# A change to a kernel

A Trainium2 kernel in Tile for eight cores. Each change is traced through the code before it is run; then its result is given, and at the end why.

## The inputs

From the reference program:

~~~python
D_MODEL = 2048
BATCH = 1
SEQ = 256
DEPTH = 1
N_MEM = 256
ATT_HEAD_DIM = 128
ATT_WIDTH = D_MODEL // 2
ATT_HEADS = ATT_WIDTH // ATT_HEAD_DIM
MOBA_BLOCK = 256
MOBA_TOPK = 3
Q_CHUNK = 64
SGU_WIDTH = D_MODEL // 2
SGU_CHUNK = 128
SGU_GROUP_DIM = 128
SGU_GROUPS = SGU_WIDTH // SGU_GROUP_DIM
MEM_HEADS = 4
MEM_WIDTH = D_MODEL // 2
MEM_HEAD_DIM = MEM_WIDTH // MEM_HEADS
N_BRANCH = 3
DN_ALPHA = (2 * DEPTH) ** 0.25
DN_BETA = (8 * DEPTH) ** -0.25
LN_EPS = 1e-5
IN_WIDTHS = (ATT_WIDTH, ATT_WIDTH, ATT_WIDTH, ATT_WIDTH,
             SGU_WIDTH, SGU_WIDTH, SGU_WIDTH,
             MEM_WIDTH, MEM_WIDTH,
             N_BRANCH * D_MODEL)
kernel_name = 'moba_gmlp_memxattn_gated_hybrid'
_first_inputs = setup_float32
_narrow_inputs = setup_float32
~~~

The reference program's inputs, by name, type and shape, before any split over the cores:

~~~text
x: bfloat16 [1, 256, 2048]
mem: bfloat16 [1, 256, 2048]
w_in: bfloat16 [2048, 15360]
w_mem_k: bfloat16 [2048, 1024]
w_mem_v: bfloat16 [2048, 1024]
w_s: bfloat16 [8, 128, 128]
b_s: bfloat16 [8, 128]
ln_v_g: bfloat16 [1024]
ln_v_b: bfloat16 [1024]
w_branch_attn: bfloat16 [1024, 2048]
w_branch_sgu: bfloat16 [1024, 2048]
w_branch_mem: bfloat16 [1024, 2048]
w_out: bfloat16 [2048, 2048]
ln_g: bfloat16 [2048]
ln_b: bfloat16 [2048]
~~~

## The kernel

This version passes the check below.

~~~python
from contextlib import ExitStack
from concourse import mybir
import concourse.bass as bass
from concourse.libnrt import PhysicalAddress, get_dma_mask_from_physical, logical_to_physical_core_id
AF = mybir.ActivationFunctionType
ALU = mybir.AluOpType
AX = mybir.AxisListType
BF = mybir.dt.bfloat16
F32 = mybir.dt.float32
C8 = ("core_a", "core_b", "hbm")
ALPHA = 2.0 ** 0.25
EPS = 1e-5
WBUFS = 8
INFLIGHT = 3
def input_shard_spec():
    return {
        "mem": (None, None, C8),
        "w_mem_k": (None, C8),
        "w_mem_v": (None, C8),
        "w_s": (C8, None, None),
        "b_s": (C8, None),
        "ln_v_g": (C8,),
        "ln_v_b": (C8,),
        "w_branch_attn": (None, C8),
        "w_branch_sgu": (None, C8),
        "w_branch_mem": (None, C8),
        "w_out": (None, C8),
        "ln_g": (C8,),
        "ln_b": (C8,),
    }
def _route(arm, to_rank):
    base = arm.logical - arm.logical % 8
    dst = logical_to_physical_core_id(base + to_rank, arm.node_id_4, trn_type="TRN2")
    return PhysicalAddress.from_phys(dst), get_dma_mask_from_physical(arm.pa.phys, dst)
def _take(mask, n, taken=0):
    picked = [e for e in range(16) if (mask & ~taken) >> e & 1][:n]
    assert len(picked) == n
    return sum(1 << e for e in picked)
def kernel(tc, ins, outs):
    nc = tc.nc
    V, S, G, T = nc.vector, nc.scalar, nc.gpsimd, nc.tensor
    groups = [list(range(8))]
    out = outs[0]
    with (
        tc.sbuf_pool(name="per", bufs=1) as P,
        tc.tile_pool(name="wring", bufs=WBUFS) as WR,
        tc.tile_pool(name="work", bufs=2) as W,
        tc.psum_pool(name="ps", bufs=7) as PS,
        tc.psum_pool(name="pst", bufs=1) as PST,
        ExitStack() as es,
    ):
        def ptile(shape, dt, name):
            return P.tile(shape, dt, name=name)
        memT = ptile([128, 8, 2, 256], BF, "memT")
        Qp = ptile([128, 2, 256], BF, "Qp")
        Kp = ptile([128, 2, 256], BF, "Kp")
        D0 = ptile([128, 2, 2, 128], BF, "D0")
        D1 = ptile([128, 2, 256], BF, "D1")
        D2 = ptile([128, 2, 256], BF, "D2")
        D3 = ptile([128, 2, 256], BF, "D3")
        vst_all = ptile([128, 8, 2, 6], F32, "vst_all")
        Yb = [ptile([128, 8, 256], BF, f"Yall{i}") for i in range(3)]
        Mall = [[ptile([128, 8, 128], BF, f"Mall{i}{c}") for c in range(2)] for i in range(2)]
        zst_all = [ptile([128, 8, 6], F32, f"zst_all{i}") for i in range(2)]
        Fall = [ptile([128, 8, 256], BF, f"Fall{i}") for i in range(2)]
        ident = ptile([128, 128], BF, "ident")
        G.memset(ident[:], 0.0)
        G.affine_select(out=ident[:], in_=ident[:], compare_op=ALU.not_equal, fill=1.0, base=0,
                        pattern=[[-1, 128]], channel_multiplier=1)
        ET = mybir.EngineType
        es.enter_context(tc.manual_schedule(engines={ET.PE, ET.DVE, ET.Activation, ET.Pool, ET.SP}))
        warm = PST.tile([128, 128], BF, name="warm", tag="pst")
        for _ in range(16):
            T.transpose(warm[:], ident[:], ident[:])
        x2 = ins["x"][0]
        w_in = ins["w_in"]
        xn = ptile([128, 2, 2048], BF, "xn")
        loads = []
        def load(dst, src, paced=True, q=nc.sync, ahead=INFLIGHT):
            d = q.dma_start(out=dst, in_=src)
            if paced:
                if len(loads) >= ahead:
                    tc.add_manual_dep(d.ins, loads[-ahead], mybir.DependencyInfo(
                        mybir.DependencyClass.Sync, mybir.DependencyReason.DATA), reason="pace")
                loads.append(d.ins.name)
            return d
        def wtile(name, shape=(128, 8, 256)):
            return WR.tile(list(shape), BF, name=name, tag="w")
        def cols_half(off, hf, name, ahead=INFLIGHT):
            t = wtile(name)
            load(t[:], w_in[hf * 1024:(hf + 1) * 1024, bass.ds(off, 256)].rearrange("(a p) c -> p a c", p=128),
                 ahead=ahead)
            return t
        def load_x(cq):
            load(xn[:, :, cq * 512:(cq + 1) * 512],
                 x2[:, cq * 512:(cq + 1) * 512].rearrange("(t p) d -> p t d", p=128), ahead=5)
        load_x(0)
        load_x(1)
        def unit_off(q, par, hof, even, odd):
            return q.snap(par * ((odd - even) * 1024) + hof + even * 1024)
        apid = nc.scalar.partition_id()
        apar, ahof = nc.scalar.snap(apid % 2), nc.scalar.snap((apid // 2) * 256)
        auo = [unit_off(nc.scalar, apar, ahof, 2, 5), unit_off(nc.scalar, apar, ahof, 0, 1)]
        pid = nc.sync.partition_id()
        par = nc.sync.snap(pid % 2)
        hof = nc.sync.snap((pid // 2) * 256)
        gof = nc.sync.snap(pid * 256)
        suo = [unit_off(nc.sync, par, hof, 2, 5), unit_off(nc.sync, par, hof, 0, 1)]
        wch = []
        def load_chunk(c, q, uo):
            t = wtile(f"wch{c}", (128, 2, 4, 256))
            for u in range(2):
                n = 2 if c == u == 0 else 1
                for i in range(n):
                    w = 4 // n
                    r0 = c * 512 + i * w * 128
                    load(t[:, u, i * w:(i + 1) * w, :],
                         w_in[r0:r0 + w * 128, bass.ds(uo[u], 256)].rearrange("(a p) c -> p a c", p=128), q=q, ahead=6)
            wch.append(t)
        load_chunk(0, nc.scalar, auo)
        load_x(2)
        load_chunk(1, nc.sync, suo)
        load_x(3)
        load_chunk(2, nc.sync, suo)
        load_chunk(3, nc.sync, suo)
        memn = ptile([128, 2, 256], BF, "memn")
        load(memn[:], ins["mem"][0].rearrange("(t p) d -> p t d", p=128), ahead=5)
        uo3, uo2 = unit_off(nc.sync, par, hof, 4, 8), unit_off(nc.sync, par, hof, 3, 6)
        qoff = nc.sync.snap(hof + 7 * 1024)
        qrow = nc.sync.snap(par * 1024)
        wsn = ptile([128, 128], BF, "wsn")
        bsr = ptile([1, 128], BF, "bsr")
        lvg = ptile([128, 128], BF, "lvg")
        lvb = ptile([128, 128], BF, "lvb")
        lg = ptile([128, 256], BF, "lg")
        lb = ptile([128, 256], BF, "lb")
        vpid = nc.vector.partition_id()
        vgof = nc.vector.snap(vpid * 256)
        vpar = nc.vector.snap(vpid % 2)
        vrow = nc.vector.snap(vpar * 8)
        voth = nc.vector.snap(1 - vpar)
        aoth = nc.scalar.snap(1 - apar)
        cmask = ptile([128, 128], F32, "cmask")
        G.memset(cmask[:], 0.0)
        G.affine_select(out=cmask[:], in_=cmask[:], compare_op=ALU.is_ge, fill=-1e30, base=0,
                        pattern=[[-1, 128]], channel_multiplier=1)
        umask = ptile([128, 128], BF, "umask")
        G.memset(umask[:], 1.0)
        G.affine_select(out=umask[:], in_=umask[:], compare_op=ALU.is_ge, fill=0.0, base=0,
                        pattern=[[1, 128]], channel_multiplier=-1)
        onesr = ptile([1, 128], BF, "onesr")
        V.memset(onesr[:], 1.0)
        dia = ptile([128, 2, 128], BF, "dia")
        for i, a2 in enumerate((2.375, 2 * ALPHA - 2.375)):
            V.tensor_scalar(out=dia[:, i, :], in0=ident[:], scalar1=a2, scalar2=None, op0=ALU.mult)
        epst = ptile([128, 1], F32, "epst")
        V.memset(epst[:], EPS)
        with tc.collective(
            replica_groups=groups,
            shared_outs=[memT[:], Qp[:], Kp[:], D0[:], D1[:], D2[:], D3[:], vst_all[:], *[y[:] for y in Yb],
                         *[m[:] for ms in Mall for m in ms], *[z[:] for z in zst_all], *[f[:] for f in Fall]],
            sems=23,
        ) as cc:
            nsem = [0]
            def sem():
                nsem[0] += 1
                return cc.sems[nsem[0] - 1]
            done = sem()
            sent = []
            def bcast(dst, src, pat):
                s = sem()
                inc = cc.remote_dma_broadcast_einops(dst, src, remote_sem=s, repeat=pat, local_sem=done)
                cc.wait_inc(s, inc, acquire=[dst])
                sent.append((nc.gpsimd.remote_dma_broadcast_local_sem_inc, src))
            def transfer(arm, to, mask, s, src, dst):
                pa, _ = _route(arm, to)
                return bass.RemoteDMATransfer(
                    dma_engine_mask=mask, srcs=[src],
                    dsts=[bass.Dst(dst, rid=pa.rid, pnc=pa.pnc, write_sem=s.sem)], alu_op=bass.HOSTGEN_ALU_COPY)
            def pair_send(dst, src_of, dst_of):
                s = sem()
                for arm in tc.SwitchCoreId([ET.Pool], n=128):
                    me = arm.logical % 8
                    mask = _take(_route(arm, me ^ 1)[1], 16)
                    cc.remote_dma_fused([transfer(arm, me ^ 1, mask, s, src_of(me % 2), dst_of(me % 2))], local_sem=done)
                cc.wait_inc(s, 16, acquire=[dst])
                sent.append((16, src_of(0)))
            def exchange(ps, D, name, shape, mine_on_dve):
                st = ptile(shape, BF, name)
                own, oth = (vpar, aoth) if mine_on_dve else (apar, voth)
                e1, e2 = (V.tensor_copy, S.copy) if mine_on_dve else (S.copy, V.tensor_copy)
                e2(out=st[:].unsqueeze(1), in_=ps[:, bass.ds(oth, 1)])
                e1(out=D[:, bass.ds(own, 1)], in_=ps[:, bass.ds(own, 1)])
                pair_send(D[:], lambda p: st[:], lambda p: D[:, p])
            def send_root(t, groups_, lsem, last):
                ss = [sem() for _ in groups_]
                for arm in tc.SwitchCoreId([ET.Pool], n=128):
                    me = arm.logical % 8
                    if me == 0:
                        for s, g in zip(ss, groups_):
                            cc.wait_inc(s, 8 * len(g), acquire=[Fall[t][:, g[0]:g[-1] + 1, :]])
                    else:
                        s = next(s for s, g in zip(ss, groups_) if me in g)
                        m = _take(_route(arm, 0)[1], 8)
                        src = Fall[t][:, 0, :]
                        cc.remote_dma_fused([transfer(arm, 0, m, s, src, Fall[t][:, me, :])], local_sem=lsem)
                        cc.wait_inc(lsem, 8, acquire_for_writing=[src], block_collective=last)
            xT = ptile([128, 16, 256], BF, "xT")
            def tp(cq):
                for hp in range(2):
                    pt = PS.tile([128, 2, 256], BF, name="pt", tag="ps")
                    for a in range(2):
                        for st in range(2):
                            k = cq * 4 + hp * 2 + a
                            T.transpose(pt[:, a, st * 128:(st + 1) * 128], xn[:, st, k * 128:(k + 1) * 128], ident[:])
                    k = cq * 4 + hp * 2
                    (V.tensor_copy if hp == 0 else S.copy)(out=xT[:, k:k + 2, :], in_=pt[:])
            ps0 = PS.tile([128, 2, 256], F32, name="ps0", tag="ps")
            ps1 = PS.tile([128, 2, 256], F32, name="ps1", tag="ps")
            def u0(c):
                for a in range(4 * c, 4 * c + 4):
                    for st in range(2):
                        T.matmul(ps0[:, st, :], lhsT=xT[:, a, st * 128:(st + 1) * 128], rhs=wch[c][:, 0, a % 4, :],
                                 start=(a == 0 and st == 0), stop=(a == 15 and st == 1))
            def u1(c):
                for a in range(4 * c, 4 * c + 4):
                    for ch in range(2):
                        T.matmul(ps1[:, ch, :], lhsT=wch[c][:, 1, a % 4, ch * 128:(ch + 1) * 128], rhs=xT[:, a, :],
                                 start=(a == 0 and ch == 0), stop=(a == 15 and ch == 1))
            tp(0)
            tp(1)
            u0(0)
            u1(0)
            tp(2)
            u0(1)
            u1(1)
            tp(3)
            u0(2)
            u1(2)
            u0(3)
            exchange(ps0[:].rearrange("p s (h c) -> p h s c", h=2), D0, "st0", [128, 2, 128], True)
            u1(3)
            exchange(ps1[:], D1, "st1", [128, 256], False)
            def proj2(ps, ws, hf):
                for a in range(8 * hf, 8 * hf + 8):
                    for ch in range(2):
                        T.matmul(ps[:, ch, :], lhsT=ws[hf][:, a % 8, ch * 128:(ch + 1) * 128], rhs=xT[:, a, :],
                                 start=(a == 0 and ch == 0), stop=(a == 15 and ch == 1))
            w_u3 = [cols_half(uo3, hf, f"wu3{hf}", ahead=4) for hf in range(2)]
            w_u2 = [cols_half(uo2, 0, "wu20")]
            load(wsn[:], ins["w_s"][0], paced=False)
            load(bsr[:], ins["b_s"][:, :], paced=False)
            load(lvg[:], ins["ln_v_g"][:].partition_broadcast(128), paced=False)
            load(lvb[:], ins["ln_v_b"][:].partition_broadcast(128), paced=False)
            w_u2.append(cols_half(uo2, 1, "wu21"))
            ps3 = PS.tile([128, 2, 256], F32, name="ps3", tag="ps")
            proj2(ps3, w_u3, 0)
            mp = PS.tile([128, 2, 256], BF, name="mp", tag="ps")
            mTmine = ptile([128, 2, 256], BF, "mTmine")
            mv_ = memn[:].rearrange("p t (q b) -> p t b q", b=2)
            for b in range(2):
                for t in range(2):
                    T.transpose(mp[:, b, t * 128:(t + 1) * 128], mv_[:, t, b, :], ident[:])
            V.tensor_copy(out=mTmine[:], in_=mp[:])
            xTh = ptile([128, 8, 256], BF, "xTh")
            V.tensor_copy(out=xTh[:], in_=xT[:, bass.ds(vrow, 8), :])
            vg = ptile([128, 2, 128], F32, "vg")
            S.activation(vg[:], D0[:, 1], AF.Gelu_apprx_tanh)
            vst = ptile([128, 2, 6], F32, "vst")
            for st in range(2):
                V.bn_stats(vst[:, st, :], vg[:, st, :])
            bcast(vst_all[:], vst[:], "R p t f -> S p R t f")
            proj2(ps3, w_u3, 1)
            exchange(ps3[:], D3, "st3", [128, 256], True)
            ps2 = PS.tile([128, 2, 256], F32, name="ps2", tag="ps")
            proj2(ps2, w_u2, 0)
            qT, kT, va = D1[:, 0], D1[:, 1], D0[:, 0]
            sc = 128.0 ** -0.5
            s_ps = []
            for i in range(2):
                n = 128 * (i + 1)
                sp = PS.tile([128, n], F32, name=f"s_ps{i}", tag="ps")
                T.matmul(sp[:], lhsT=qT[:, i * 128:(i + 1) * 128], rhs=kT[:, 0:n], start=True, stop=True)
                s_ps.append(sp)
            proj2(ps2, w_u2, 1)
            w_qc = wtile("w_qc")
            load(w_qc[:], w_in[bass.ds(qrow, 1024), bass.ds(qoff, 256)].rearrange("(a p) c -> p a c", p=128))
            ps_q = PS.tile([128, 2, 256], F32, name="ps_q", tag="ps")
            for a in range(8):
                for ch in range(2):
                    T.matmul(ps_q[:, ch, :], lhsT=w_qc[:, a, ch * 128:(ch + 1) * 128], rhs=xTh[:, a, :],
                             start=(a == 0 and ch == 0), stop=(a == 7 and ch == 1))
            exchange(ps2[:], D2, "st2", [128, 256], False)
            bcast(memT[:], mTmine[:], "R p b m -> S p R b m")
            def softmax_rows(src, n, scale, name):
                nm = W.tile([128, 1], F32, name=f"nm_{name}", tag="nm")
                V.tensor_reduce(out=nm[:], in_=src, axis=AX.X, op=ALU.max, negate=True)
                if scale != 1.0:
                    V.tensor_scalar(out=nm[:], in0=nm[:], scalar1=scale, scalar2=None, op0=ALU.mult)
                pe = W.tile([128, n], F32, name=f"pe_{name}", tag="pe")
                sm = W.tile([128, 1], F32, name=f"sm_{name}", tag="sm")
                S.activation(pe[:], src, AF.Exp, bias=nm[:], scale=scale, accum_out=sm[:])
                return pe, sm
            def normalize(pe, sm, n, name):
                rc = W.tile([128, 1], F32, name=f"rc_{name}", tag="rc")
                V.reciprocal(rc[:], sm[:])
                pb = W.tile([128, n], BF, name=f"pb_{name}", tag="pb")
                V.tensor_scalar(out=pb[:], in0=pe[:], scalar1=rc[:], scalar2=None, op0=ALU.mult)
                return pb
            ssb = []
            for i in range(2):
                n = 128 * (i + 1)
                sb = W.tile([128, n], F32, name=f"ssb{i}", tag="ssb")
                if i:
                    V.tensor_scalar(out=sb[:, 0:128], in0=s_ps[i][:, 0:128], scalar1=sc, scalar2=None, op0=ALU.mult)
                V.scalar_tensor_tensor(out=sb[:, n - 128:n], in0=s_ps[i][:, n - 128:n], scalar=sc, in1=cmask[:],
                                       op0=ALU.mult, op1=ALU.add)
                ssb.append(sb)
            ug = ptile([128, 256], F32, "ug")
            S.activation(ug[:], D3[:, 0], AF.Gelu_apprx_tanh)
            stq = ptile([128, 2, 256], BF, "stq")
            V.tensor_copy(out=stq[:], in_=ps_q[:])
            pair_send(Qp[:], lambda p: stq[:], lambda p: Qp[:])
            vmv = ptile([128, 2, 2], F32, "vmv")
            vrs = ptile([128, 2], F32, "vrs")
            vsd = ptile([128, 2], F32, "vsd")
            vln = ptile([128, 2, 128], BF, "vln")
            vtm = ptile([128, 2, 128], F32, "vtm")
            for st in range(2):
                V.bn_aggr(vmv[:, st, :], vst_all[:, :, st, :])
            S.activation(vsd[:], vmv[:, :, 1], AF.Sqrt, bias=epst[:])
            V.reciprocal(vrs[:], vsd[:])
            for st in range(2):
                V.tensor_scalar(out=vtm[:, st, :], in0=vg[:, st, :], scalar1=vmv[:, st, 0:1], scalar2=vrs[:, st:st + 1],
                                op0=ALU.subtract, op1=ALU.mult)
            V.tensor_tensor(out=vtm[:], in0=vtm[:], in1=lvg[:].unsqueeze(1).to_broadcast([128, 2, 128]), op=ALU.mult)
            V.tensor_tensor(out=vln[:], in0=vtm[:], in1=lvb[:].unsqueeze(1).to_broadcast([128, 2, 128]), op=ALU.add)
            ex = [softmax_rows(ssb[i][:], 128 * (i + 1), 1.0, f"a{i}") for i in range(2)]
            pba = [normalize(*ex[i], 128 * (i + 1), f"a{i}") for i in range(2)]
            def silu2(src, name):
                th = W.tile([128, 256], F32, name=f"th_{name}", tag="th")
                S.activation(th[:], src, AF.Tanh, scale=0.5)
                sz = ptile([128, 256], F32, f"sz_{name}")
                V.scalar_tensor_tensor(out=sz[:], in0=th[:], scalar=1.0, in1=src, op0=ALU.add, op1=ALU.mult)
                return sz
            def finish(ysrc, sz, name, slot):
                y = ptile([128, 256], BF, f"y_{name}")
                d = V.scalar_tensor_tensor(out=y[:], in0=ysrc, scalar=0.5, in1=sz[:], op0=ALU.mult, op1=ALU.mult)
                bcast(Yb[slot][:], y[:], "R p m -> S p R m")
                return d.ins.name
            gt = ptile([128, 3, 2, 2, 128], F32, "gt")
            def gate_load(br):
                goff = nc.sync.snap(gof + (9216 + br * 2048))
                return [cols_half(goff, hf, f"wg{br}{hf}") for hf in range(2)]
            def gate_out(br, gp):
                S.activation(gt[:, br].rearrange("p t c k -> p c t k"),
                             gp[:].rearrange("p c (t k) -> p c t k", t=2), AF.Tanh, scale=0.5)
            wg1 = gate_load(1)
            w_kc = wtile("w_kc", (128, 8, 2, 128))
            load(w_kc[:], ins["w_mem_k"].rearrange("(a p b) c -> p a b c", p=128, b=2))
            w_vc = wtile("w_vc", (128, 8, 2, 128))
            load(w_vc[:], ins["w_mem_v"].rearrange("(a p b) c -> p a b c", p=128, b=2))
            gp1 = PS.tile([128, 2, 256], F32, name="gp1", tag="ps")
            proj2(gp1, wg1, 0)
            wtp = PST.tile([128, 128], BF, name="wtp", tag="pst")
            T.transpose(wtp[:], wsn[:], ident[:])
            wsT = ptile([128, 128], BF, "wsT")
            V.tensor_tensor(out=wsT[:], in0=wtp[:], in1=umask[:], op=ALU.mult)
            proj2(gp1, wg1, 1)
            gate_out(1, gp1)
            ps_k = PS.tile([128, 256], F32, name="ps_k", tag="ps")
            for a in range(16):
                T.matmul(ps_k[:], lhsT=w_kc[:, a // 2, a % 2, :], rhs=memT[:, a // 2, a % 2, :],
                         start=(a == 0), stop=(a == 15))
            V.tensor_copy(out=Kp[:, bass.ds(vpar, 1)], in_=ps_k[:].unsqueeze(1))
            pair_send(Kp[:], lambda p: Kp[:, p], lambda p: Kp[:, p])
            Qs = ptile([128, 2, 256], BF, "Qs")
            V.tensor_tensor(out=Qs[:], in0=ps_q[:], in1=Qp[:], op=ALU.add)
            mx_ps = PS.tile([128, 256], F32, name="mx_ps", tag="ps")
            for st in range(2):
                T.matmul(mx_ps[:, st * 128:(st + 1) * 128], lhsT=vln[:, st, :], rhs=wsT[:], start=True, stop=False)
                T.matmul(mx_ps[:, st * 128:(st + 1) * 128], lhsT=onesr[:], rhs=bsr[:], start=False, stop=True)
            PTa = ptile([128, 2, 256], BF, "PTa")
            ptp = PST.tile([128, 2, 256], BF, name="ptp", tag="pst")
            for i in range(2):
                for j in range(i + 1):
                    T.transpose(ptp[:, j, i * 128:(i + 1) * 128], pba[i][:, j * 128:(j + 1) * 128], ident[:])
            V.tensor_copy(out=PTa[:, 0, :], in_=ptp[:, 0, :])
            V.tensor_copy(out=PTa[:, 1, 128:256], in_=ptp[:, 1, 128:256])
            um = ptile([128, 256], F32, "um")
            V.tensor_tensor(out=um[:], in0=mx_ps[:], in1=ug[:], op=ALU.mult)
            sz_g = silu2(D2[:, 1], "g")
            sz_a = silu2(D2[:, 0], "a")
            sz_c = silu2(D3[:, 1], "c")
            finish(um[:], sz_g, "g", 1)
            ps_vc = PS.tile([128, 2, 128], F32, name="ps_vc", tag="ps")
            for mt in range(2):
                for a in range(16):
                    T.matmul(ps_vc[:, mt, :], lhsT=memT[:, a // 2, a % 2, mt * 128:(mt + 1) * 128],
                             rhs=w_vc[:, a // 2, a % 2, :], start=(a == 0), stop=(a == 15))
            vc = ptile([128, 2, 128], BF, "vc")
            V.tensor_copy(out=vc[:], in_=ps_vc[:])
            wg0 = gate_load(0)
            gp0 = PS.tile([128, 2, 256], F32, name="gp0", tag="ps")
            proj2(gp0, wg0, 0)
            ya_ps = PS.tile([128, 256], F32, name="ya_ps", tag="ps")
            T.matmul(ya_ps[:, 0:128], lhsT=va[:, 0, :], rhs=PTa[:, 0, 0:128], start=True, stop=True)
            T.matmul(ya_ps[:, 128:256], lhsT=va[:, 0, :], rhs=PTa[:, 0, 128:256], start=True, stop=False)
            T.matmul(ya_ps[:, 128:256], lhsT=va[:, 1, :], rhs=PTa[:, 1, 128:256], start=False, stop=True)
            finish(ya_ps[:], sz_a, "a", 0)
            l_ps = []
            for i in range(2):
                lp = PS.tile([128, 256], F32, name=f"l_ps{i}", tag="ps")
                for h in range(2):
                    T.matmul(lp[:], lhsT=Qs[:, h, i * 128:(i + 1) * 128], rhs=Kp[:, h, :],
                             start=(h == 0), stop=(h == 1))
                l_ps.append(lp)
            exm = [softmax_rows(l_ps[i][:], 256, 1.0 / 16.0, f"m{i}") for i in range(2)]
            pbm = [normalize(*exm[i], 256, f"m{i}") for i in range(2)]
            proj2(gp0, wg0, 1)
            gate_out(0, gp0)
            wg2 = gate_load(2)
            gp2 = PS.tile([128, 2, 256], F32, name="gp2", tag="ps")
            for a in range(4):
                for ch in range(2):
                    T.matmul(gp2[:, ch, :], lhsT=wg2[0][:, a, ch * 128:(ch + 1) * 128], rhs=xT[:, a, :],
                             start=(a == 0 and ch == 0), stop=False)
            ptm = PST.tile([128, 2, 256], BF, name="ptm", tag="pst")
            PTm = ptile([128, 2, 256], BF, "PTm")
            for i in range(2):
                for j in range(2):
                    T.transpose(ptm[:, j, i * 128:(i + 1) * 128], pbm[i][:, j * 128:(j + 1) * 128], ident[:])
            V.tensor_copy(out=PTm[:], in_=ptm[:])
            for a in range(4, 8):
                for ch in range(2):
                    T.matmul(gp2[:, ch, :], lhsT=wg2[0][:, a, ch * 128:(ch + 1) * 128], rhs=xT[:, a, :],
                             start=False, stop=False)
            yc_ps = PS.tile([128, 256], F32, name="yc_ps", tag="ps")
            for j in range(2):
                T.matmul(yc_ps[:], lhsT=vc[:, j, :], rhs=PTm[:, j, :], start=(j == 0), stop=(j == 1))
            yc_done = finish(yc_ps[:], sz_c, "c", 2)
            proj2(gp2, wg2, 1)
            gate_out(2, gp2)
            w_b = [None] * 3
            for br, n in ((1, "w_branch_sgu"), (0, "w_branch_attn"), (2, "w_branch_mem")):
                t = wtile(f"w_b{br}")
                load(t[:], ins[n].rearrange("(a p) c -> p a c", p=128))
                w_b[br] = t
            w_o = []
            for hf in range(2):
                t = wtile(f"w_o{hf}")
                d = load(t[:], ins["w_out"][hf * 1024:(hf + 1) * 1024, :].rearrange("(a p) c -> p a c", p=128))
                if hf == 0:
                    tc.add_manual_dep(d.ins, yc_done, mybir.DependencyInfo(
                        mybir.DependencyClass.Sync, mybir.DependencyReason.DATA), reason="y_c first")
                w_o.append(t)
            load(lg[:], ins["ln_g"][:].partition_broadcast(128), paced=False)
            load(lb[:], ins["ln_b"][:].partition_broadcast(128), paced=False)
            xr = ptile([128, 2, 256], BF, "xr")
            V.tensor_copy(out=xr[:], in_=xn[:, :, bass.ds(vgof, 256)])
            lgh = ptile([128, 256], F32, "lgh")
            def branch(t, ct):
                acc = None
                for br in (1, 0, 2):
                    bp = PS.tile([128, 128], F32, name=f"bp{br}{t}{ct}", tag="ps")
                    for h in range(8):
                        T.matmul(bp[:], lhsT=w_b[br][:, h, ct * 128:(ct + 1) * 128],
                                 rhs=Yb[br][:, h, t * 128:(t + 1) * 128], start=(h == 0), stop=(h == 7))
                    tm = ptile([128, 128], F32, f"mt{br}{t}{ct}")
                    V.scalar_tensor_tensor(out=tm[:], in0=gt[:, br, t, ct], scalar=1.0, in1=bp[:],
                                           op0=ALU.add, op1=ALU.mult)
                    if acc is None:
                        acc = tm
                    else:
                        dst = ptile([128, 128], BF if br == 2 else F32, f"ma{br}{t}{ct}")
                        V.tensor_tensor(out=dst[:], in0=acc[:], in1=tm[:], op=ALU.add)
                        acc = dst
                bcast(Mall[t][ct][:], acc[:], "R p m -> S p R m")
            for t in range(2):
                for ct in range(2):
                    branch(t, ct)
            o3 = out[0].rearrange("(t p) (r c) -> t p r c", p=128, c=256)
            zst = [ptile([128, 6], F32, f"zst{t}") for t in range(2)]
            z = []
            def outproj(t):
                op = PS.tile([128, 256], F32, name=f"op{t}", tag="ps")
                for i in range(2):
                    T.matmul(op[:], lhsT=dia[:, i, :], rhs=xr[:, t, :], start=(i == 0), stop=False)
                for ct in range(2):
                    for r in range(8):
                        T.matmul(op[:], lhsT=Mall[t][ct][:, r, :], rhs=w_o[r // 4][:, (r * 2 + ct) % 8, :],
                                 start=False, stop=(r == 7 and ct == 1))
                z.append(op)
            zmv = [ptile([128, 2], F32, f"zmv{t}") for t in range(2)]
            zsd = [ptile([128, 1], F32, f"zsd{t}") for t in range(2)]
            zrs = [ptile([128, 1], F32, f"zrs{t}") for t in range(2)]
            zw = [ptile([128, 256], F32, f"zw{t}") for t in range(2)]
            def stats(t):
                V.bn_stats(zst[t][:], z[t][:])
                bcast(zst_all[t][:], zst[t][:], "R p f -> S p R f")
            def center(t):
                V.bn_aggr(zmv[t][:], zst_all[t][:])
                S.activation(zsd[t][:], zmv[t][:, 1:2], AF.Sqrt, bias=epst[:], scale=0.25)
                V.scalar_tensor_tensor(out=zw[t][:], in0=z[t][:], scalar=zmv[t][:, 0:1], in1=lgh[:],
                                       op0=ALU.subtract, op1=ALU.mult)
                V.reciprocal(zrs[t][:], zsd[t][:])
            lsem = sem()
            def final(t):
                fin = Fall[t][:, 0, :]
                V.scalar_tensor_tensor(out=fin, in0=zw[t][:], scalar=zrs[t][:], in1=lb[:], op0=ALU.mult, op1=ALU.add)
            V.tensor_scalar(out=lgh[:], in0=lg[:], scalar1=0.5, scalar2=None, op0=ALU.mult)
            outproj(0)
            stats(0)
            outproj(1)
            center(0)
            stats(1)
            final(0)
            send_root(0, [range(1, 8)], lsem, False)
            center(1)
            final(1)
            cc.wait_inc(done, sum(n for n, _ in sent), acquire_for_writing=[a for _, a in sent], block_collective=True)
            send_root(1, [range(1, 4), range(4, 8)], lsem, True)
            with tc.If(pid == 0):
                nc.sync.dma_start(out=o3[0], in_=Fall[0][:])
                for h in range(2):
                    nc.sync.dma_start(out=o3[1][:, h * 4:(h + 1) * 4, :], in_=Fall[1][:, h * 4:(h + 1) * 4, :])
~~~

## The check

Each version is built for the chip and then run in the instruction-level simulator with its race detector on. The run must end, and the outputs must be finite and agree with the reference within bounds. A version can fail by a data race, a semaphore race, a deadlock, NaN or inf, wrong values, a read of memory that it has not written, or a refusal by the build. The simulator fills memory that was never written with NaN and refuses most reads of bytes that still belong to an earlier tile. Tile gives a tile its slot at its first write; tiles of one tag take their slots in the order in which the code first writes them, while other ready work may be reordered; a deadlock over slots is found when the kernel is built.

## Change 1, to the kernel above

~~~diff
--- before.py
+++ after.py
@@ -84,6 +84,9 @@
                         mybir.DependencyClass.Sync, mybir.DependencyReason.DATA), reason="pace")
                 loads.append(d.ins.name)
             return d
+        def after(d, name):
+            tc.add_manual_dep(d.ins, name, mybir.DependencyInfo(
+                mybir.DependencyClass.Sync, mybir.DependencyReason.DATA), reason="exchange first")
         def wtile(name, shape=(128, 8, 256)):
             return WR.tile(list(shape), BF, name=name, tag="w")
         def cols_half(off, hf, name, ahead=INFLIGHT):
@@ -91,11 +94,10 @@
             load(t[:], w_in[hf * 1024:(hf + 1) * 1024, bass.ds(off, 256)].rearrange("(a p) c -> p a c", p=128),
                  ahead=ahead)
             return t
-        def load_x(cq):
-            load(xn[:, :, cq * 512:(cq + 1) * 512],
-                 x2[:, cq * 512:(cq + 1) * 512].rearrange("(t p) d -> p t d", p=128), ahead=5)
-        load_x(0)
-        load_x(1)
+        def load_x(c0, c1):
+            load(xn[:, :, c0:c1], x2[:, c0:c1].rearrange("(t p) d -> p t d", p=128), ahead=6)
+        load_x(0, 512)
+        load_x(512, 768)
         def unit_off(q, par, hof, even, odd):
             return q.snap(par * ((odd - even) * 1024) + hof + even * 1024)
         apid = nc.scalar.partition_id()
@@ -118,9 +120,10 @@
                          w_in[r0:r0 + w * 128, bass.ds(uo[u], 256)].rearrange("(a p) c -> p a c", p=128), q=q, ahead=6)
             wch.append(t)
         load_chunk(0, nc.scalar, auo)
-        load_x(2)
+        load_x(768, 1024)
+        load_x(1024, 1536)
         load_chunk(1, nc.sync, suo)
-        load_x(3)
+        load_x(1536, 2048)
         load_chunk(2, nc.sync, suo)
         load_chunk(3, nc.sync, suo)
         memn = ptile([128, 2, 256], BF, "memn")
@@ -150,16 +153,13 @@
                         pattern=[[1, 128]], channel_multiplier=-1)
         onesr = ptile([1, 128], BF, "onesr")
         V.memset(onesr[:], 1.0)
-        dia = ptile([128, 2, 128], BF, "dia")
-        for i, a2 in enumerate((2.375, 2 * ALPHA - 2.375)):
-            V.tensor_scalar(out=dia[:, i, :], in0=ident[:], scalar1=a2, scalar2=None, op0=ALU.mult)
         epst = ptile([128, 1], F32, "epst")
         V.memset(epst[:], EPS)
         with tc.collective(
             replica_groups=groups,
             shared_outs=[memT[:], Qp[:], Kp[:], D0[:], D1[:], D2[:], D3[:], vst_all[:], *[y[:] for y in Yb],
                          *[m[:] for ms in Mall for m in ms], *[z[:] for z in zst_all], *[f[:] for f in Fall]],
-            sems=23,
+            sems=25,
         ) as cc:
             nsem = [0]
             def sem():
@@ -190,21 +190,27 @@
                 own, oth = (vpar, aoth) if mine_on_dve else (apar, voth)
                 e1, e2 = (V.tensor_copy, S.copy) if mine_on_dve else (S.copy, V.tensor_copy)
                 e2(out=st[:].unsqueeze(1), in_=ps[:, bass.ds(oth, 1)])
-                e1(out=D[:, bass.ds(own, 1)], in_=ps[:, bass.ds(own, 1)])
+                i = e1(out=D[:, bass.ds(own, 1)], in_=ps[:, bass.ds(own, 1)])
                 pair_send(D[:], lambda p: st[:], lambda p: D[:, p])
-            def send_root(t, groups_, lsem, last):
-                ss = [sem() for _ in groups_]
+                return i.ins.name
+            to_root = {}
+            def send_root(t, pieces, lsem, last):
+                ss = [sem() for _ in pieces]
                 for arm in tc.SwitchCoreId([ET.Pool], n=128):
                     me = arm.logical % 8
                     if me == 0:
-                        for s, g in zip(ss, groups_):
-                            cc.wait_inc(s, 8 * len(g), acquire=[Fall[t][:, g[0]:g[-1] + 1, :]])
+                        for s, (g, k) in zip(ss, pieces):
+                            cc.wait_inc(s, 8 * len(g), acquire=[Fall[t][k, g[0]:g[-1] + 1, :]])
                     else:
-                        s = next(s for s, g in zip(ss, groups_) if me in g)
                         m = _take(_route(arm, 0)[1], 8)
-                        src = Fall[t][:, 0, :]
-                        cc.remote_dma_fused([transfer(arm, 0, m, s, src, Fall[t][:, me, :])], local_sem=lsem)
-                        cc.wait_inc(lsem, 8, acquire_for_writing=[src], block_collective=last)
+                        for s, (g, k) in zip(ss, pieces):
+                            if me in g:
+                                cc.remote_dma_fused([transfer(arm, 0, m, s, Fall[t][k, 0, :], Fall[t][k, me, :])],
+                                                    local_sem=lsem)
+                                to_root[me] = to_root.get(me, 0) + 8
+                        if last:
+                            cc.wait_inc(lsem, to_root[me], acquire_for_writing=[f[:, 0, :] for f in Fall],
+                                        block_collective=True)
             xT = ptile([128, 16, 256], BF, "xT")
             def tp(cq):
                 for hp in range(2):
@@ -290,7 +296,7 @@
                 for ch in range(2):
                     T.matmul(ps_q[:, ch, :], lhsT=w_qc[:, a, ch * 128:(ch + 1) * 128], rhs=xTh[:, a, :],
                              start=(a == 0 and ch == 0), stop=(a == 7 and ch == 1))
-            exchange(ps2[:], D2, "st2", [128, 256], False)
+            u2_done = exchange(ps2[:], D2, "st2", [128, 256], False)
             bcast(memT[:], mTmine[:], "R p b m -> S p R b m")
             def softmax_rows(src, n, scale, name):
                 nm = W.tile([128, 1], F32, name=f"nm_{name}", tag="nm")
@@ -345,7 +351,7 @@
                 return sz
             def finish(ysrc, sz, name, slot):
                 y = ptile([128, 256], BF, f"y_{name}")
-                d = V.scalar_tensor_tensor(out=y[:], in0=ysrc, scalar=0.5, in1=sz[:], op0=ALU.mult, op1=ALU.mult)
+                d = V.scalar_tensor_tensor(out=y[:], in0=ysrc, scalar=0.25 / ALPHA, in1=sz[:], op0=ALU.mult, op1=ALU.mult)
                 bcast(Yb[slot][:], y[:], "R p m -> S p R m")
                 return d.ins.name
             gt = ptile([128, 3, 2, 2, 128], F32, "gt")
@@ -359,7 +365,7 @@
             w_kc = wtile("w_kc", (128, 8, 2, 128))
             load(w_kc[:], ins["w_mem_k"].rearrange("(a p b) c -> p a b c", p=128, b=2))
             w_vc = wtile("w_vc", (128, 8, 2, 128))
-            load(w_vc[:], ins["w_mem_v"].rearrange("(a p b) c -> p a b c", p=128, b=2))
+            after(load(w_vc[:], ins["w_mem_v"].rearrange("(a p b) c -> p a b c", p=128, b=2)), u2_done)
             gp1 = PS.tile([128, 2, 256], F32, name="gp1", tag="ps")
             proj2(gp1, wg1, 0)
             wtp = PST.tile([128, 128], BF, name="wtp", tag="pst")
@@ -451,8 +457,7 @@
                 t = wtile(f"w_o{hf}")
                 d = load(t[:], ins["w_out"][hf * 1024:(hf + 1) * 1024, :].rearrange("(a p) c -> p a c", p=128))
                 if hf == 0:
-                    tc.add_manual_dep(d.ins, yc_done, mybir.DependencyInfo(
-                        mybir.DependencyClass.Sync, mybir.DependencyReason.DATA), reason="y_c first")
+                    after(d, yc_done)
                 w_o.append(t)
             load(lg[:], ins["ln_g"][:].partition_broadcast(128), paced=False)
             load(lb[:], ins["ln_b"][:].partition_broadcast(128), paced=False)
@@ -484,8 +489,7 @@
             z = []
             def outproj(t):
                 op = PS.tile([128, 256], F32, name=f"op{t}", tag="ps")
-                for i in range(2):
-                    T.matmul(op[:], lhsT=dia[:, i, :], rhs=xr[:, t, :], start=(i == 0), stop=False)
+                T.matmul(op[:], lhsT=ident[:], rhs=xr[:, t, :], start=True, stop=False)
                 for ct in range(2):
                     for r in range(8):
                         T.matmul(op[:], lhsT=Mall[t][ct][:, r, :], rhs=w_o[r // 4][:, (r * 2 + ct) % 8, :],
@@ -500,7 +504,7 @@
                 bcast(zst_all[t][:], zst[t][:], "R p f -> S p R f")
             def center(t):
                 V.bn_aggr(zmv[t][:], zst_all[t][:])
-                S.activation(zsd[t][:], zmv[t][:, 1:2], AF.Sqrt, bias=epst[:], scale=0.25)
+                S.activation(zsd[t][:], zmv[t][:, 1:2], AF.Sqrt, bias=epst[:], scale=ALPHA * ALPHA)
                 V.scalar_tensor_tensor(out=zw[t][:], in0=z[t][:], scalar=zmv[t][:, 0:1], in1=lgh[:],
                                        op0=ALU.subtract, op1=ALU.mult)
                 V.reciprocal(zrs[t][:], zsd[t][:])
@@ -508,19 +512,21 @@
             def final(t):
                 fin = Fall[t][:, 0, :]
                 V.scalar_tensor_tensor(out=fin, in0=zw[t][:], scalar=zrs[t][:], in1=lb[:], op0=ALU.mult, op1=ALU.add)
-            V.tensor_scalar(out=lgh[:], in0=lg[:], scalar1=0.5, scalar2=None, op0=ALU.mult)
+            V.tensor_scalar(out=lgh[:], in0=lg[:], scalar1=ALPHA, scalar2=None, op0=ALU.mult)
+            near, far, tok = range(1, 4), range(4, 8), slice(0, 128)
             outproj(0)
             stats(0)
             outproj(1)
             center(0)
+            final(0)
+            send_root(0, [(near, tok), (far, tok)], lsem, False)
             stats(1)
-            final(0)
-            send_root(0, [range(1, 8)], lsem, False)
             center(1)
             final(1)
             cc.wait_inc(done, sum(n for n, _ in sent), acquire_for_writing=[a for _, a in sent], block_collective=True)
-            send_root(1, [range(1, 4), range(4, 8)], lsem, True)
+            send_root(1, [(near, tok), (far, slice(0, 64)), (far, slice(64, 128))], lsem, True)
             with tc.If(pid == 0):
-                nc.sync.dma_start(out=o3[0], in_=Fall[0][:])
-                for h in range(2):
-                    nc.sync.dma_start(out=o3[1][:, h * 4:(h + 1) * 4, :], in_=Fall[1][:, h * 4:(h + 1) * 4, :])
+                for t in range(2):
+                    nc.sync.dma_start(out=o3[t][:, 0:4, :], in_=Fall[t][:, 0:4, :])
+                    for k in [tok] if t == 0 else [slice(0, 64), slice(64, 128)]:
+                        nc.sync.dma_start(out=o3[t][k, 4:8, :], in_=Fall[t][k, 4:8, :])
~~~

### Trace

1. Hunks in order.
 - A helper `after` adds a Sync dependency.
 - `load_x(c0, c1)` now loads `xn` in five pieces with `ahead=6`.
 - `dia` and its two DVE writes are gone.
 - `sems` goes from 23 to 25.
 - `exchange` returns the name of the copy `e1`.
 - `send_root` takes (ranks, partitions) pieces, drops the `lsem` wait in the t=0 call, and keeps its sums in `to_root`.
 - `u2_done` gates the `w_vc` load.
 - `finish` scales by `0.25 / ALPHA`.
 - `outproj` uses `ident`, `center` scales by `ALPHA * ALPHA`, and `lgh` by `ALPHA`.
 - `final(0)` and `send_root(0, ...)` move ahead of `stats(1)`.
 - The output DMAs are split into five.

2. Does `xn` stay fully written? The pieces are 0:512, 512:768, 768:1024, 1024:1536 and 1536:2048, which together cover all 2048 columns. `tp(1)` reads columns 512 to 1023, so it waits for two DMAs into the same tile, both issued earlier in the code. Every column has a writer.

3. Can the pacing form a cycle? The list runs x0, x1a (indices 0, 1), then chunk 0 with n=2 for u=0 and n=1 for u=1 (2, 3, 4), then 768:1024 (5), 1024:1536 (6), chunk 1 (7, 8). Index 5 sees five entries and gets no dependency. Index 6 depends on 0, 7 on 1, and 8 on 2. Each edge points to an earlier load that waits on nothing later, so no cycle comes from these.

4. Can `after(load(w_vc...), u2_done)` block its own cause? `u2_done` is the ACT copy of `ps2` into `D2`. It needs `proj2(ps2, w_u2, 0)` and `proj2(ps2, w_u2, 1)`, whose loads stand on SP before `w_qc`, `wg1`, `w_kc` and `w_vc`. The ring order is wch0-3, wu30, wu31, wu20, wu21, w_qc, wg10, wg11, w_kc, w_vc. `w_vc` is the thirteenth tile and reuses the slot of the fifth, wu30, read by `proj2(ps3, w_u3, 0)` well before. PE work ahead of the `ps2` matmuls uses x, chunk weights, `w_u3` and `w_u2` only. SP can stand at `w_vc` while ACT finishes.

5. Does the algebra hold? Before, z was 2αx plus the branch sum; `dia` summed to `2 * ALPHA`. Now y is smaller by 0.5/(0.25/α) = 2α, so z becomes x plus sum/(2α), exactly z_old/(2α). The variance is smaller by 4α², and 0.25·4α² = α², the new Sqrt scale, so `epst` keeps its meaning. The gain factor 0.5·2α = α agrees with `lgh`. The matmul of `ident` against `xr` is bf16 by bf16 with `start=True`, so the accumulation opens once. The values agree.

6. Are there enough semaphores? `done` 1; broadcasts: vst, memT, three Y, four Mall, two zst = 11; pair sends: four exchanges, Qp, Kp = 6; `lsem` 1. That gives 19. Old roots took 1 + 2, total 22 of 23; new roots take 2 + 3, total 24 of 25. One is spare in each, and the index reaches 23 at most.

7. Does moving `send_root(0, ...)` before `stats(1)` lock the ranks? Rank 0's Pool may stop for peers' `Fall[0]`. A peer sends that after `final(0)`, which needs `zst_all[0]` from all ranks. Those come from `stats(0)`, issued before on every Pool queue. Nothing in `final(0)` needs `zst_all[1]`, so the order alone is free of a cycle.

8. Do root arrival counts match? Each `transfer(arm, 0, m, ...)` uses `_take(..., 8)`, so 8 increments. For `near`, ranks 1 to 3, rank 0 waits 24 and gets 3·8. For `far`, ranks 4 to 7, it waits 32 and gets 4·8. In the last call the two far halves have separate semaphores, 32 each. Slices 0:64 and 64:128 cover the partitions, and the output DMAs read 0:4 whole and 4:8 by the same pieces. The arrivals balance.

9. Does the sender's `lsem` wait match what its core really adds? The lines are `to_root[me] = to_root.get(me, 0) + 8` and `cc.wait_inc(lsem, to_root[me], ...)`. `to_root` is a Python dict keyed by `me`, created once outside the calls. The loop is `for arm in tc.SwitchCoreId([ET.Pool], n=128)` with `me = arm.logical % 8`. `_route` computes `base = arm.logical - arm.logical % 8`, so arms with logical numbers of 8 and more are provided for. With 128 arms, each `me` occurs sixteen times: `me` = 1 for logical 1, 9, 17, up to 121.

10. The trips for `me` = 1. In the t=0 call, arm 1 leaves `to_root[1]` = 8, arm 9 makes it 16, a middle arm 57 (the eighth) makes it 64, arm 121 makes it 128. In the t=1 call, arm 1 adds 8 and emits a wait of 136; arm 9 emits 144; arm 121 emits 256. At run time one core executes one arm per call. The core with logical 1 sends once at t=0 and once at t=1, each through 8 engines, so `lsem` gains 16. It is asked for 136.

11. The far trips: for `me` = 4, t=0 leaves 128; in t=1 arm 4 adds 16 and emits 144, while its core adds 8 + 16 = 24. The first eight arms therefore already hold excessive counts, because the whole t=0 loop has run before the t=1 loop starts. Even the smallest emitted wait exceeds the real increments for ranks 1 to 7.

12. Can anything else raise `lsem`, or could `wait_inc` be lenient? `lsem` is passed only as `local_sem` in these sends; the pair sends and broadcasts use `done`. The old code waited 8 per call after each send of 8, so the argument is the increment still to be met, constant per arm. The body of `SwitchCoreId` is not printed; the arm count rests on `n=128` and on the modulo arithmetic. If it gave only eight arms, the sums would be 16 and 24 and correct.

13. Are remaining accesses sound? `Fall[t][:, 0, :]` is written once per core by `final(t)`, so the dropped t=0 wait exposes no overwrite. `done` still covers every broadcast and pair-send source. Rank 0 takes no `lsem` wait, and it has no root send.

14. Weighing: the scaling, load pieces, semaphore pool and reordered tail all close. The fault met is the last `lsem` wait on ranks 1 to 7, where a build-time tally over all arms is used as a per-core run-time count. It is independent of schedule: 136 against 16, and 144 against 24. Pool on those cores is expected to wait for ever. The forecast is a hang, with the unseen arm enumeration as the main doubt.

Verdict before the run: it deadlocks (chance of passing: 12 in 100).

### Result

The version deadlocked.

~~~text
concourse.bass_interp.DeadlockException: Deadlock detected!
 Core 6 deadlocked waiting for Sem97 (barrier_Pool_Activation_PE_DVE_SP_release), sem=0 is_ge 1 in instruction I-4897
 Core 6 deadlocked waiting for Sem117 (collective_16_88), sem=24 is_ge 384 in instruction I-6112
~~~

## Trying a fix

Steps 9 to 11 found it. Core 6 stops at `sem=24 is_ge 384`: 24 is its 8 + 16 increments, while 384 is the last tally for `me` = 6 over sixteen arms, 16·8 + 16·16. The repair needs a total counted once per call, independent of arms.

~~~diff
--- before.py
+++ after.py
@@ -194,7 +194,8 @@
                 pair_send(D[:], lambda p: st[:], lambda p: D[:, p])
                 return i.ins.name
-            to_root = {}
+            to_root = []
             def send_root(t, pieces, lsem, last):
                 ss = [sem() for _ in pieces]
+                to_root.extend(g for g, _ in pieces)
                 for arm in tc.SwitchCoreId([ET.Pool], n=128):
                     me = arm.logical % 8
@@ -208,7 +209,6 @@
                                 cc.remote_dma_fused([transfer(arm, 0, m, s, Fall[t][k, 0, :], Fall[t][k, me, :])],
                                                     local_sem=lsem)
-                                to_root[me] = to_root.get(me, 0) + 8
                         if last:
-                            cc.wait_inc(lsem, to_root[me], acquire_for_writing=[f[:, 0, :] for f in Fall],
+                            cc.wait_inc(lsem, 8 * sum(me in g for g in to_root), acquire_for_writing=[f[:, 0, :] for f in Fall],
                                         block_collective=True)
             xT = ptile([128, 16, 256], BF, "xT")
~~~

`to_root` now holds five rank groups, filled before each arm loop. Ranks 1 to 3 occur in two of them and wait for 16; ranks 4 to 7 occur in three and wait for 24, which core 6 had reached. Arms announce 0, 16 or 24, which the join pads. No semaphore or buffer is added. The main risk is a race or wrong value in the new tail that the deadlock hid. Chance of passing: 88 in 100.

The patched version passed the check.

The run confirms that a total taken once per call cures the hang; the patched version was not run on a chip. Ranks 1 to 3 now announce 16 and ranks 4 to 7 announce 24, their true sends, so the targets are lower than the faulty ones, yet every send is still counted and no order is added. Nothing of the change is given up, and no other printed count is summed over arms. The rescaling, the load pieces and the reordered tail passed together, none tested alone.

## Why change 1 failed

The deciding rule, from the code: a per-core count must not be summed across arms of which a core runs one. Before the change `cc.wait_inc(lsem, 8, ...)` stood beside one send of 8 per call, with no tally to carry between arms. The hang came in the simulator on a built program. A chip (not run) would hang too: the Trainium skill's page "Debugging Trainium Hangs" lists unsatisfiable semaphore waits as a cause.

The trace in hindsight. Steps 9 to 11 decided it, finding the shared key. Step 12's doubt about the number of arms, resting on the unprinted `SwitchCoreId`, is settled by 384 = 16 · 24.

Step 14's "144 against 24" is not the count printed: the message prints a target of 384. Arms may announce different totals on one semaphore, and what follows their join waits for the largest, which 384 is. The near figure 136 is not printed in the message either.

Step 4 is false in "uses x, chunk weights, `w_u3` and `w_u2` only": the `mp` transposes read `memn`, and the `s_ps` matmuls read `D1` before `proj2(ps2, w_u2, 1)`. Its verdict survives, since `memn` is loaded earlier and `D1` needs no `w_vc`.

Step 7 is false in "Rank 0's Pool may stop for peers' `Fall[0]`": that `wait_inc` has no `block_collective`, so it only declares a count and holds no engine. The patched version's pass agrees with its verdict that the new order is free of a cycle.

To carry over. When a semaphore target is accumulated in Python inside a loop over core arms, check that the tally is not shared between traced arms, and compare the final total with what a single core adds at run time.
